# A change to a kernel

A Trainium2 kernel in raw Bass. Each change is traced through the code before it is run; then its result is given, and at the end why.

## The inputs

From the reference program:

~~~python
D_MODEL = 1024
BATCH = 1
SEQ = 1024
DEPTH = 1
POOL_WINDOWS = (2, 4, 8, 16)
POOL_GROUPS = len(POOL_WINDOWS)
POOL_WIDTH = D_MODEL
POOL_GROUP_DIM = POOL_WIDTH // POOL_GROUPS
SSM_EXPAND = 2
SSM_INNER = SSM_EXPAND * D_MODEL
SSM_HEAD_DIM = 64
SSM_HEADS = SSM_INNER // SSM_HEAD_DIM
SSM_GROUPS = 8
SSM_HEADS_PER_GROUP = SSM_HEADS // SSM_GROUPS
SSM_STATE = 128
SSM_CONV = 4
SSM_CHUNK = 128
SSM_CONV_DIM = SSM_INNER + 2 * SSM_GROUPS * SSM_STATE
SSM_NORM_GROUP = SSM_INNER // SSM_GROUPS
N_BRANCHES = 2
SPLITS = (
    POOL_WIDTH,
    POOL_WIDTH + SSM_INNER,
    POOL_WIDTH + SSM_INNER + SSM_CONV_DIM,
    POOL_WIDTH + SSM_INNER + SSM_CONV_DIM + SSM_HEADS,
    POOL_WIDTH + SSM_INNER + SSM_CONV_DIM + SSM_HEADS + D_MODEL,
)
IN_COLS = POOL_WIDTH + SSM_INNER + SSM_CONV_DIM + SSM_HEADS + N_BRANCHES * D_MODEL
PEER_HEADS = 8
PEER_KEYS = 128
PEER_EXPERTS = PEER_KEYS * PEER_KEYS
PEER_QUERY = 256
PEER_HALF = PEER_QUERY // 2
PEER_TOPK = 16
def setup_inputs(seed: int = 0) -> dict:
    key = jax.random.key(seed)
    ks = jax.random.split(key, 20)
    f32 = jnp.float32
    nrm = lambda k, shape, scale: jax.random.normal(k, shape, f32) * scale
    dt0 = jnp.exp(jax.random.uniform(ks[6], (DEPTH, SSM_HEADS), f32)
                  * (math.log(0.1) - math.log(0.001)) + math.log(0.001))
    return {
        "x": nrm(ks[0], (BATCH, SEQ, D_MODEL), 1.0),
        "w_in": nrm(ks[1], (DEPTH, D_MODEL, IN_COLS), D_MODEL ** -0.5),
        "pool_w": nrm(ks[2], (DEPTH, POOL_GROUPS, POOL_GROUP_DIM, POOL_GROUP_DIM), POOL_GROUP_DIM ** -0.5),
        "pool_scale": 1.0 + nrm(ks[3], (DEPTH, POOL_WIDTH), 0.02),
        "conv_w": nrm(ks[4], (DEPTH, SSM_CONV, SSM_CONV_DIM), SSM_CONV ** -0.5),
        "conv_b": nrm(ks[5], (DEPTH, SSM_CONV_DIM), 0.02),
        "dt_bias": dt0 + jnp.log(-jnp.expm1(-dt0)),
        "a_log": jnp.log(jax.random.uniform(ks[7], (DEPTH, SSM_HEADS), f32, 1.0, 16.0)),
        "d_skip": 1.0 + nrm(ks[8], (DEPTH, SSM_HEADS), 0.02),
        "ssm_norm_w": 1.0 + nrm(ks[9], (DEPTH, SSM_INNER), 0.02),
        "ssm_out": nrm(ks[10], (DEPTH, SSM_INNER, D_MODEL), SSM_INNER ** -0.5),
        "w_out": nrm(ks[11], (DEPTH, D_MODEL, D_MODEL), D_MODEL ** -0.5 * DN_BETA),
        "ln1_g": 1.0 + nrm(ks[12], (DEPTH, D_MODEL), 0.02),
        "ln1_b": nrm(ks[13], (DEPTH, D_MODEL), 0.02),
        "w_q": nrm(ks[14], (DEPTH, D_MODEL, PEER_HEADS * PEER_QUERY), D_MODEL ** -0.5),
        "sub_keys": nrm(ks[15], (DEPTH, 2, PEER_KEYS, PEER_HALF), PEER_HALF ** -0.5),
        "expert_u": nrm(ks[16], (DEPTH, PEER_EXPERTS, D_MODEL), D_MODEL ** -0.5),
        "expert_v": nrm(ks[17], (DEPTH, PEER_EXPERTS, D_MODEL), DN_BETA),
        "ln2_g": 1.0 + nrm(ks[18], (DEPTH, D_MODEL), 0.02),
        "ln2_b": nrm(ks[19], (DEPTH, D_MODEL), 0.02),
    }
def setup_inputs(seed=0):
    import zlib
    import numpy as np
    out = dict(_drawn_inputs(seed))
    spreads = {}
    factors = {'pool_scale': 3.237, 'd_skip': 3.517, 'ssm_norm_w': 2.791, 'ln2_g': 2.907, 'ln2_b': 2.842}
    for name, (base, spread) in spreads.items():
        noise = np.random.default_rng([zlib.crc32(name.encode()), seed]).standard_normal(out[name].shape)
        drawn = base * np.exp(spread * noise) if base else spread * noise
        out[name] = __import__('jax').numpy.asarray(drawn.astype(out[name].dtype))
    for name, factor in factors.items():
        out[name] = (out[name] * factor).astype(out[name].dtype)
    return out
~~~

## The kernel

This version passes the check below. Parts that the changes do not touch are left out, as marked.

~~~python
from contextlib import ExitStack
import concourse.bass as bass
from concourse import mybir
ALU = mybir.AluOpType
ACT = mybir.ActivationFunctionType
AX = mybir.AxisListType
F32 = mybir.dt.float32
U32 = mybir.dt.uint32
ds = bass.ds
P = 128
SEQ = 1024
D = 1024
KD = D // P
T = 256
NT = T // P
NC = SEQ // T
# ... lines 17 to 19 left out
HEADS = 32
HD = 64
GROUPS = 8
HG = HEADS // GROUPS
GW = HG * HD
TAPS = 4
PH = 8
KEYS = 128
TOPK = 16
UNITS = NT * PH
# ... lines 30 to 34 left out
RING = 4
# ... lines 36 to 46 stand in the diff
        def sb(name, shape, dt=F32):
            return ctx.enter_context(nc.sbuf_tensor(name, shape, dt))
        def pb(name):
            return ctx.enter_context(nc.psum_tensor(name, [P, 512], F32))
        def sem(name):
# ... lines 52 to 61 stand in the diff
        wdt_s = sb("wdt_s", [P, KD, HEADS])
# ... lines 63 to 65 left out
        cw = sb("cw", [P, AJ * 4 * 2, TAPS])
        cbias = sb("cbias", [P, AJ * 4 * 2])
        psc = sb("psc", [P, KD])
        nw = sb("nw", [P, INNER // P])
# ... lines 70 to 80 stand in the diff
        xtok = early[:, 4 * T:4 * T + NT * 512].rearrange("p (t c) -> p t c", t=NT)
        hT = early[:, :].rearrange("p (k t) -> p k t", k=KD)
        BT, CT = sb("BT", [P, 2, T]), sb("CT", [P, 2, T])
        btok = sb("btok", [P, NT, 256])
        zy = sb("zy", [P, 2 * NT * 512])
        zs = zy[:, 0:NT * 512].rearrange("p (t c) -> p t c", t=NT)
        yg = zy[:, NT * 512:].rearrange("p (t c) -> p t c", t=NT)
# ... lines 88 to 105 stand in the diff
        nacum, eacum, dst, cdec = (sb(n, [P, NTH]) for n in ("nacum", "eacum", "dst", "cdec"))
# ... lines 107 to 132 left out
        idxp, gatep = sb("idxp", [P, UNITS + 1, TOPK], U32), sb("gatep", [P, UNITS, TOPK])
        hp = sb("hp", [P, NT, D])
        icur = [sb(f"icur{b}", [P, TOPK], U32) for b in range(2)]
# ... lines 136 to 141 stand in the diff
        const_made = sem("const_made")
        dve_ready = sem("dve_ready")
        a_made = sem("a_made")
        w_ready = [sem(f"w_ready{r}") for r in range(RING)]
        block_done = sem("block_done")
        xt_ready = sem("xt_ready")
        pw_ready = sem("pw_ready")
        xres_ready = sem("xres_ready")
# ... lines 150 to 162 stand in the diff
        pair_merged = sem("pair_merged")
        ln1_var, ln1_std, h_ready = sem("ln1_var"), sem("ln1_std"), sem("h_ready")
        topk_done = sem("topk_done")
# ... lines 166 to 178 stand in the diff
            return ap.unsqueeze(len(s)).to_broadcast(s + [n])
        def heads(table, t, j, gg):
            return table[:, ds(t * HEADS + j * 2 * HG + gg * HG, HG)]
        def weave(slots, front, per_slot=1):
# ... lines 183 to 187 left out
        def emptied(eng, c, m):
            eng.wait_ge(main_free, c * MAINS + m + BANKS)
        def unturned(eng, c, m):
            eng.wait_ge(turn_free, c * TURNS + m + BANKS)
        block = ctx.enter_context(nc.Block())
        @block.sync
        def _(sp):
# ... lines 195 to 207 left out
            def load_xt(c):
                sp.dma_start(xT[:, :, :], xt[:, :, ds(c * T, T)]).then_inc(xt_ready, 16)
# ... lines 210 to 216 stand in the diff
                with sp.Fori(0, 2) as m:
                    load_blocks(c, BA + m * 4)
                sp.wait_ge(turn_ready, c * TURNS + AJ * TA + TURNED)
                sp.dma_start(xres, x[ds(c * T, T), :].rearrange("(t p) d -> p t d", p=P)).then_inc(xres_ready, 16)
                with sp.Fori(0, 4) as m:
                    load_blocks(c, BA + 8 + m * 4)
# ... lines 223 to 228 left out
        def _(pool):
# ... lines 230 to 238 left out
            pool.affine_select(out=mask[:, :, :], in_=mask[:, :, :], compare_op=ALU.is_ge, fill=NEG, base=0,
                               pattern=[[0, HG], [1, P]], channel_multiplier=-1).then_inc(const_made, 1)
            pool.iota(iota[:, :], pattern=[[1, NCAND]], base=0, channel_multiplier=0,
                      allow_small_or_imprecise_dtypes=True).then_inc(const_made, 1)
# ... lines 243 to 258 stand in the diff
                                                    ).then_inc(row_ready[k % ROWS], 16)
        @block.tensor
        def _(pe):
            def block_in(c, turns, n):
                pe.wait_ge(w_ready[n % RING], (c * (BLOCKS // RING) + turns + n // RING + 1) * 16)
                return ring[n % RING]
            def bank(c, m, n):
                pe.wait_ge(main_free, c * MAINS + m + n + 1)
                return main[n % 2]
            def turn_bank(c, m, n):
                pe.wait_ge(turn_free, c * TURNS + m + n + 1)
                return turn[n % 2]
# ... lines 271 to 282 left out
            def dt_stage(c):
                pe.wait_ge(st_used, c * 4 * AJ + STATE)
                for t in range(NT):
                    for k in range(KD):
                        last = pe.matmul(stbank[:, 256 + t * HEADS:256 + (t + 1) * HEADS], xT[:, k, t * P:(t + 1) * P],
                                         wdt_s[:, k, :], start=(k == 0), stop=(k == KD - 1))
                last.then_inc(dt_proj, 1)
                pe.wait_ge(adt_ready, c + 1)
                pe.matmul(stbank[:, 320:320 + NTH], upper[:, :], adt[:, :], start=True, stop=True)
# ... lines 292 to 302 stand in the diff
                    last = pe.matmul(lbank[:, h * P:(h + 1) * P],
# ... lines 304 to 306 left out
            def scan_outputs(c, j, s):
                t, gg = s // 2, s % 2
# ... lines 309 to 318 left out
                last.then_inc(y_ready, 1)
# ... lines 320 to 343 stand in the diff
                                                BT[:, ct, t * P:(t + 1) * P], ident[:, :])
# ... lines 345 to 358 stand in the diff
                            scan_scores(c, j, s + 1)
# ... lines 360 to 373 stand in the diff
                    lo, hi = block_in(c, BA // RING, 3 * q + 1), block_in(c, BA // RING, 3 * q + 2)
                    dst_ = bank(c, AJ * MA, 2 * q + 1)
                    for ct in range(2):
                        for k in range(2 * KD):
# ... lines 378 to 383 stand in the diff
                    dst_ = bank(c, AJ * MA + MC, n)
                    tokens(dst_, w, merged).then_inc(block_done, 1)
                pe.wait_ge(h_ready, c + 1)
                for n in range(4):
                    dst_ = turn_bank(c, AJ * TA, n)
                    for ct in range(2):
                        for t in range(NT):
# ... lines 391 to 397 stand in the diff
                        channels(dst_, w, hT).then_inc(block_done, 1)
# ... lines 399 to 409 left out
                    for hh in range(4):
                        if hh < 3:
                            query(hh + 1)
# ... lines 413 to 423 stand in the diff
                act.wait_ge(block_done, c * BLOCKS + blocks + RING)
                return main[m % 2]
            def turned(c, m, n):
# ... lines 427 to 443 stand in the diff
                act.wait_ge(dt_u, c + 1)
                act.activation(dtl[:, :], dtu[:, :], ACT.Ln).then_inc(dt_ln, 1)
                act.wait_ge(dec_in, c + 1)
                act.activation(dst[:, :], dst[:, :], ACT.Exp)
# ... lines 448 to 463 stand in the diff
                src = filled(c, j * 8 + 7, 6)[:, :].rearrange("p (a t) -> p a t", a=2)
                tail = ptail[:, ds(j * 2, 2), :]
                act.copy(praw[:, :, HALO:], src).then_inc(main_free, 1)
                act.copy(praw[:, :, 0:HALO], tail)
                act.drain()
                act.copy(tail, praw[:, :, T:T + HALO]).then_inc(pool_raw, 1)
            def front_a3(c, j):
# ... lines 471 to 493 stand in the diff
                act.wait_ge(rms_in, c * AJ + j + 1)
                act.activation(rms[:, :], rms[:, :], ACT.Sqrt).then_inc(rms_sqrt, 1)
                act.wait_ge(rms_rstd, c * AJ + j + 1)
                for s in range(4):
                    y = yg[:, s // 2, (s % 2) * GW:(s % 2 + 1) * GW]
# ... lines 499 to 505 stand in the diff
                                              scale=nw[:, ds(k, 1)])
                    last.then_inc(turn_free, 1)
            def front_pair(c, q):
                if q >= 2:
                    act.wait_ge(pair_merged, c * 4 + q - 1)
                flat = lexp[:, q % 2, :, :].rearrange("p a b -> p (a b)")
                act.activation(flat, filled(c, BA + 3 * q + 1, 0)[:, :], ACT.Sigmoid).then_inc(main_free, 1)
                flat = mm[:, q % 2, :, :].rearrange("p a b -> p (a b)")
                act.copy(flat, filled(c, BA + 3 * q + 3, 1)[:, :]).then_inc(main_free, 1)
            def front_w(c):
                for n in range(4):
                    src = filled(c, BA + BC + n + 1, n)[:, :].rearrange("p (t n) -> p t n", t=NT)
                    act.copy(hf[:, :, n * 256:(n + 1) * 256], src).then_inc(main_free, 1)
                act.wait_ge(ln1_var, c + 1)
                act.activation(lstd[:, :], lstd[:, :], ACT.Sqrt).then_inc(ln1_std, 1)
                for n in range(4):
                    src = turned(c, AJ * TA, n)[:, :].rearrange("p (a t) -> p a t", a=2)
                    act.copy(hT[:, 2 * n:2 * n + 2, :], src).then_inc(turn_free, 1)
            def front_d(c, i, half):
# ... lines 525 to 541 left out
                elif half == 3:
# ... lines 543 to 550 stand in the diff
                act.wait_ge(out_ready, c * NT + t + 1)
                act.dma_start(out[ds(c * T + t * P, P), :], acc[:, :]).then_inc(out_done, 16)
            def superchunk(cf, cp):
                if cf is not None:
                    front_dt(cf)
                with act.Fori(0, AJ) as j:
                    if cf is not None:
                        front_a1(cf, j)
                    if cp is not None:
# ... lines 560 to 570 stand in the diff
                    if cf is not None:
                        front_pair(cf, 2 * i)
                    if cp is not None:
# ... lines 574 to 584 stand in the diff
                            front_d(cf, i, 2 * b)
                        if cp is not None:
# ... lines 587 to 599 stand in the diff
            superchunk(0, None)
# ... lines 601 to 605 left out
        def _(dve):
            def front_dt(c):
# ... lines 608 to 637 left out
                dve.tensor_tensor(dst[:, :], stbank[:, 384:384 + NTH], nacum[:, :], ALU.add).then_inc(dec_in, 1)
# ... lines 639 to 662 stand in the diff
                src, dst_, reach = praw, psa, 1
                for w in range(4):
# ... lines 665 to 689 left out
# ... lines 690 to 696 stand in the diff
                t, gg = s // 2, s % 2
                n = c * 4 * AJ + j * 4 + s
                xv = xtok[:, t, gg * GW:(gg + 1) * GW].rearrange("p (h d) -> p h d", h=HG)
                dve.tensor_tensor(xd[:, s % 2, :].rearrange("p (h d) -> p h d", h=HG), xv,
                                  spread(heads(dt_, t, j, gg), HD), ALU.mult)
# ... lines 702 to 711 stand in the diff
# ... lines 712 to 736 left out
            def rms_scale(c, j):
                dve.drain()
                dve.tensor_scalar(rms[:, :], rms[:, :], 1.0 / GW, EPS, ALU.mult, ALU.add).then_inc(rms_in, 1)
                yield
# ... lines 741 to 759 stand in the diff
# ... lines 760 to 764 left out
            def front_pair(c, q):
                g = lexp[:, q % 2, :, :].rearrange("p a b -> p (a b)")
                m = mm[:, q % 2, :, :].rearrange("p a b -> p (a b)")
                dst_ = mflat[:, q * 512:(q + 1) * 512]
                emptied(dve, c, AJ * MA + 2 * q + 2)
                dve.tensor_tensor(m, m, g, ALU.mult)
                dve.drain()
                dve.tensor_tensor(dst_, dst_, m, ALU.add).then_inc(pair_merged, 1)
                yield
# ... lines 774 to 881 left out
            def front_d(c, i, quarter):
                if quarter < 2:
                    yield from side_topk(c, i, 2 * quarter)
                    yield from side_topk(c, i, 2 * quarter + 1)
                elif quarter == 2:
                    yield from candidates()
                else:
                    yield from choose(c, i)
            def take_over():
                dve.tensor_copy(idxp[:, 0:UNITS, :], idxf[:, :, :])
# ... lines 892 to 898 stand in the diff
                    dve.wait_ge(row_ready[k % ROWS], (c * UNITS * 4 + u * 4 + k // ROWS + 1) * 16)
                    r = rows[k % ROWS][:, :]
                    last = dve.tensor_tensor_reduce(r, r, hp[:, t, :], 1.0, 0.0, ALU.mult, ALU.add, hdot[:, b, k:k + 1])
                    last.then_inc(row_free, 1)
# ... lines 903 to 910 stand in the diff
                                             in1=acc[:, :], op0=ALU.mult, op1=ALU.add).then_inc(row_free, 1)
                    yield
            def start_tile(c, t):
# ... lines 914 to 919 stand in the diff
# ... lines 920 to 931 left out
            def none():
                return iter(())
            def superchunk(cf, cp, first=False):
# ... lines 935 to 939 left out
                if e:
# ... lines 941 to 967 stand in the diff
                    if e:
                        dve.tensor_copy(idxp[:, UNITS, :], idxf[:, 0, :])
# ... lines 970 to 986 stand in the diff
# ... lines 987 to 1058 left out
~~~

## The check

Each version is built for the chip and then run in the instruction-level simulator with its race detector on. The run must end, and the outputs must be finite and agree with the reference within bounds. A version can fail by a data race, a semaphore race, a deadlock, NaN or inf, wrong values, a read of memory that it has not written, or a refusal by the build. The simulator fills memory that was never written with NaN and refuses most reads of bytes that still belong to an earlier tile. The race detector takes semaphore waits and drains, with what follows from them, as order. Queue order serves between TensorE's matmuls and transposes, except in the row-tile case below; on another engine it does not order a compute instruction's write after an earlier compute instruction's read, whatever the distance. It also counts as data races, when nothing orders them, two engines on one PSUM bank and 32-partition quadrant, reads included; two matmuls from different row tiles of one tiling mode into one bank and quadrant; and two Pool instructions in which different Q7 cores both read or both write the same 16 partitions, the cores being counted from each operand's start partition. A wait on an engine's compute instruction covers its earlier compute instructions. Most reads of SBUF or PSUM bytes last written under another tensor's name are refused, padding included.

## Change 1, to the kernel above

~~~diff
--- before.py
+++ after.py
@@ -36,11 +36,12 @@
 AJ = 4
 BA, BC, BW, BD = 8 * AJ, 12, 4, 8
 BLOCKS = BA + BC + BW + BD
-MA, MC, MW, MD = 8, 8, 4, 8
+MA, MC, MW, MD = 12, 8, 4, 8
 MAINS = AJ * MA + MC + MW + MD
-TA, TW, TD = 6, 4, 8
+TA, TW, TD = 12, 4, 8
 TURNS = AJ * TA + TW + TD
 ROWS = 8
+VPE = 4
 def build(nc, x, xt, wblocks, wdt, poolw, pscale, convw, convb, dtb, alog, dskip, normw,
           ln1g, ln1b, ln2g, ln2b, subkt, eu, ev, out):
     with ExitStack() as ctx:
@@ -52,10 +53,9 @@
             return ctx.enter_context(nc.semaphore(name))
         main = pb("main0"), pb("main1")
         turn = pb("turn0"), pb("turn1")
-        lbank = pb("lbank")
-        cbbank = pb("cbbank")
         ybank = pb("ybank")
         stbank = pb("stbank")
+        vbank = pb("vbank0"), pb("vbank1")
         ring = [sb(f"ring{r}", [P, KD, 256]) for r in range(RING)]
         xT = sb("xT", [P, KD, T])
         pw = sb("pw", [P, 2, 256])
@@ -70,11 +70,13 @@
         dtb_s, a_s, dsk = sb("dtb_s", [P, HEADS]), sb("a_s", [P, HEADS]), sb("dsk", [P, HEADS])
         ident, upper, ones = sb("ident", [P, P]), sb("upper", [P, P]), sb("ones", [P, P])
         mask = sb("mask", [P, HG, P])
+        zeros = sb("zeros", [P, P])
         iota = sb("iota", [P, NCAND])
         pcoef = sb("pcoef", [P, 4, 4])
         pfix = sb("pfix", [P, 4, 16])
         craw = sb("craw", [P, 2, 2, 3 + T])
-        cout = sb("cout", [P, 2, 2, T])
+        cdiag = sb("cdiag", [P, 2, TAPS, P])
+        cbs = cdiag[:, 0, :, :]
         ctail = sb("ctail", [P, AJ * 4 * 2, 3])
         early = sb("early", [P, 2 * KD * P])
         xs = early[:, 0:4 * T].rearrange("p (c t) -> p c t", c=4)
@@ -88,18 +90,18 @@
         xres = zy[:, :].rearrange("p (t c) -> p t c", t=NT)
         praw = sb("praw", [P, 2, HALO + T])
         ptail = sb("ptail", [P, KD, HALO])
-        pooled = sb("pooled", [P, 2, T])
         merged = sb("merged", [P, KD, T])
         state = sb("state", [P, INNER])
         lexp = sb("lexp", [P, 2, HG, P])
         gps, asb = (lexp[:, b, :, :].rearrange("p h l -> p (h l)").rearrange("p (a t) -> p a t", a=2) for b in range(2))
+        pooled = asb
         mm = sb("mm", [P, 2, HG, P])
         scr = sb("scr", [P, 4 * (HALO + T)])
         psa, psb = (scr[:, a * 2 * (HALO + T):(a + 1) * 2 * (HALO + T)].rearrange("p (a t) -> p a t", a=2) for a in range(2))
         xd, xdd = (scr[:, a * 2 * GW:(a + 1) * 2 * GW].rearrange("p (b n) -> p b n", b=2) for a in range(2))
         yt1, yt2 = sb("yt1", [P, GW]), sb("yt2", [P, GW])
         NTH = NT * HEADS
-        dtv, dte, dtu, dtl = sb("dtv", [P, NTH]), sb("dte", [P, NTH]), sb("dtu", [P, NTH]), sb("dtl", [P, NTH])
+        dtv, dte, dtu, dtl = (yt2[:, a * NTH:(a + 1) * NTH] for a in range(4))
         dt_ = sb("dt_", [P, NTH])
         adt = sb("adt", [P, NTH])
         adtc = sb("adtc", [P, NT, 2 * HG])
@@ -136,6 +138,7 @@
         hdot, hgel, hact = (sb(n, [P, 2, TOPK]) for n in ("hdot", "hgel", "hact"))
         rows = [sb(f"rows{r}", [P, D]) for r in range(ROWS)]
         acc = sb("acc", [P, D])
+        vdiag = sb("vdiag", [P, VPE, P])
         pstats, pmv = sb("pstats", [P, 2, 6]), sb("pmv", [P, 2])
         pstd, prst = sb("pstd", [P, 1]), sb("prst", [P, 1])
         const_dma = sem("const_dma")
@@ -150,13 +153,13 @@
         main_free = sem("main_free")
         turn_ready = sem("turn_ready")
         turn_free = sem("turn_free")
-        conv_raw, conv_out, conv_act = sem("conv_raw"), sem("conv_out"), sem("conv_act")
+        conv_raw = sem("conv_raw")
         pool_raw, pool_done = sem("pool_raw"), sem("pool_done")
         dt_proj, dt_abs, dt_exp, dt_u, dt_ln = (sem(n) for n in ("dt_proj", "dt_abs", "dt_exp", "dt_u", "dt_ln"))
         adt_ready, acum_ready, dec_in, dec_ready = (sem(n) for n in ("adt_ready", "acum_ready", "dec_in", "dec_ready"))
         adtc_ready = sem("adtc_ready")
-        l_ready, lexp_ready = sem("l_ready"), sem("lexp_ready")
-        cb_ready, m_done = sem("cb_ready"), sem("m_done")
+        l_ready = sem("l_ready")
+        m_done = sem("m_done")
         y_ready, y_free, st_ready, st_used = sem("y_ready"), sem("y_free"), sem("st_ready"), sem("st_used")
         rms_in, rms_sqrt, rms_rstd = sem("rms_in"), sem("rms_sqrt"), sem("rms_rstd")
         yn_ready = sem("yn_ready")
@@ -166,13 +169,14 @@
         sm_in, sm_exp = sem("sm_in"), sem("sm_exp")
         idx_ready = sem("idx_ready")
         row_ready = [sem(f"row_ready{r}") for r in range(ROWS)]
-        row_free = sem("row_free")
+        row_free, row_free_pe = sem("row_free"), sem("row_free_pe")
+        hact_ready, vdiag_ready, vsum_read = sem("hact_ready"), sem("vdiag_ready"), sem("vsum_read")
         gelu_ready = sem("gelu_ready")
         ln2_var, ln2_std, out_ready, out_done = (sem(n) for n in ("ln2_var", "ln2_std", "out_ready", "out_done"))
         BANKS = 2
-        CONV = 2
-        TURNED = 3
-        LEXP = STATE = 1
+        TURNED = 5
+        STATE = 1
+        UROWS = 2 * TOPK - VPE
         NCONST = 12
         def spread(ap, n):
             s = list(ap.shape)
@@ -210,7 +214,7 @@
             def superchunk(c):
                 with sp.Fori(0, AJ) as j:
                     load_blocks(c, j * 8)
-                    sp.wait_ge(turn_ready, c * TURNS + (j - 1) * TA + 4 + TURNED)
+                    sp.wait_ge(turn_ready, c * TURNS + (j - 1) * TA + 8 + TURNED)
                     sp.dma_start(pw[:, :, :], poolw[ds(j, 1), :, :, :].rearrange("o p k n -> (o p) k n")
                                  ).then_inc(pw_ready, 16)
                     load_blocks(c, j * 8 + 4)
@@ -243,16 +247,19 @@
             for w in range(4):
                 pool.iota(pfix[:, w, :], pattern=[[1, 16]], base=1, channel_multiplier=0,
                           allow_small_or_imprecise_dtypes=True).then_inc(const_made, 1)
-            count = pool.alloc_register("gathers_issued")
-            pool.reg_mov(count, 1)
+            by_dve, by_pe = pool.alloc_register("rows_by_dve"), pool.alloc_register("rows_by_pe")
+            pool.reg_mov(by_dve, 1)
+            pool.reg_mov(by_pe, 1)
             with pool.Fori(0, NC * UNITS // 2) as pair:
                 for b in range(2):
                     for table in (eu, ev):
                         for k in range(TOPK):
+                            after_pe = table is eu and ROWS - VPE <= k < ROWS
+                            count, used = (by_pe, row_free_pe) if after_pe else (by_dve, row_free)
                             n = pool.snap(count)
                             if table is eu and k == 0:
                                 pool.wait_ge(idx_ready, pair * 2 + b + 1)
-                            pool.wait_ge(row_free, n)
+                            pool.wait_ge(used, n)
                             pool.reg_add(count, count, 1)
                             pool.indirect_dma_start(rows[k % ROWS][:, :], None, table,
                                                     bass.IndirectOffsetOnAxis(ap=icur[b][:, k:k + 1], axis=0)
@@ -292,11 +299,7 @@
                 pe.matmul(stbank[:, 384:384 + NTH], ones[:, :], adt[:, :], start=True, stop=True).then_inc(acum_ready, 1)
             def scan_scores(c, j, s):
                 t, gg = s // 2, s % 2
-                n = c * 4 * AJ + j * 4 + s
-                pe.wait_ge(m_done, n + 2)
-                pe.matmul(cbbank[:, 0:P], BT[:, gg, t * P:(t + 1) * P], CT[:, gg, t * P:(t + 1) * P],
-                          start=True, stop=True).then_inc(cb_ready, 1)
-                pe.wait_ge(lexp_ready, n + LEXP)
+                lbank = bank(c, j * MA, 8 + s)
                 pe.matmul(lbank[:, :], ident[:, :], mask[:, :, :].rearrange("p h l -> p (h l)"), start=True, stop=False,
                           skip_group_check=True)
                 for h in range(HG):
@@ -320,24 +323,45 @@
                 pe.wait_ge(st_used, n + STATE)
                 pe.matmul(stbank[:, 0:GW], btok[:, t, gg * P:(gg + 1) * P], xdd[:, s % 2, :],
                           start=True, stop=True).then_inc(st_ready, 1)
-            def front(c):
-                pe.wait_ge(xt_ready, (c + 1) * 16)
-                dt_stage(c)
-                with pe.Fori(0, AJ) as j:
-                    for n in range(8):
-                        w = block_in(c, j * (8 // RING), n)
-                        dst_ = bank(c, j * MA, n)
-                        last = (tokens if n in (4, 5) else channels)(dst_, w, xT)
-                        last.then_inc(block_done, 1)
-                    conv0 = c * 4 * AJ + j * 4 + CONV
-                    pe.wait_ge(conv_act, conv0 + 2)
+            def convolve(c, j, n):
+                pe.wait_ge(conv_raw, c * 4 * AJ + j * 4 + n + 1)
+                dst_ = turn_bank(c, j * TA, n)
+                for ct in range(2):
+                    for k in range(TAPS):
+                        last = pe.matmul(dst_[:, ct * T:(ct + 1) * T], cdiag[:, ct, k, :], craw[:, n % 2, ct, k:k + T],
+                                         start=(k == 0), stop=(k == TAPS - 1))
+                last.then_inc(turn_ready, 1)
+            def open_sums(c, t):
+                pe.wait_ge(vsum_read, c * NT + t + 1)
+                for half in range(2):
+                    pe.matmul(vbank[half][:, :], zeros[:, :], mask[:, :, :].rearrange("p h l -> p (h l)"),
+                              start=True, stop=False, skip_group_check=True)
+            def sums(c, u, b):
+                for i in range(VPE):
+                    k = TOPK - VPE + i
+                    pe.wait_ge(vdiag_ready, (c * UNITS + u) * VPE + i + 1)
+                    pe.wait_ge(row_ready[k % ROWS], (c * UNITS * 4 + u * 4 + 2 + k // ROWS + 1) * 16)
+                    for half in range(2):
+                        last = pe.matmul(vbank[half][:, :], vdiag[:, i, :], rows[k % ROWS][:, half * 512:(half + 1) * 512],
+                                         start=False, stop=False, skip_group_check=True)
+                    last.then_inc(row_free_pe, 1)
+            def front_a1(c, j):
+                for n in range(8):
+                    w = block_in(c, j * (8 // RING), n)
+                    dst_ = bank(c, j * MA, n)
+                    last = (tokens if n in (4, 5) else channels)(dst_, w, xT)
+                    last.then_inc(block_done, 1)
+                    if 1 <= n <= 4:
+                        convolve(c, j, n - 1)
+            def front_a3(c, j):
+                    unturned(pe, c, j * TA + 2)
                     for t in range(NT):
-                        dst_ = turn_bank(c, j * TA, t)
+                        dst_ = turn_bank(c, j * TA, 4 + t)
                         for ct in range(4):
                             last = pe.transpose(dst_[:, ct * P:(ct + 1) * P], xs[:, ct, t * P:(t + 1) * P], ident[:, :])
                         last.then_inc(turn_ready, 1)
-                    pe.wait_ge(conv_act, conv0 + 4)
-                    dst_ = turn_bank(c, j * TA, 2)
+                    unturned(pe, c, j * TA + 4)
+                    dst_ = turn_bank(c, j * TA, 6)
                     for t in range(NT):
                         for ct in range(2):
                             last = pe.transpose(dst_[:, t * 256 + ct * P:t * 256 + (ct + 1) * P],
@@ -345,14 +369,20 @@
                     last.then_inc(turn_ready, 1)
                     pe.wait_ge(pw_ready, (c * AJ + j + 1) * 16)
                     pe.wait_ge(pool_done, c * AJ + j + 1)
-                    dst_ = turn_bank(c, j * TA, 3)
+                    dst_ = turn_bank(c, j * TA, 7)
                     for ct in range(2):
                         for k in range(2):
                             last = pe.matmul(dst_[:, ct * T:(ct + 1) * T], pw[:, k, ct * P:(ct + 1) * P],
                                              pooled[:, k, :], start=(k == 0), stop=(k == 1))
                     last.then_inc(turn_ready, 1)
+                    for t in range(NT):
+                        dst_ = turn_bank(c, j * TA, 8 + t)
+                        for gg in range(2):
+                            last = pe.matmul(dst_[:, gg * P:(gg + 1) * P], BT[:, gg, t * P:(t + 1) * P],
+                                             CT[:, gg, t * P:(t + 1) * P], start=True, stop=True)
+                        last.then_inc(turn_ready, 1)
                     pe.wait_ge(adtc_ready, c * AJ + j + 1)
-                    unturned(pe, c, j * TA + 3)
+                    unturned(pe, c, j * TA + 7)
                     scan_scores(c, j, 0)
                     for s in range(4):
                         if s < 3:
@@ -360,14 +390,15 @@
                         scan_outputs(c, j, s)
                     pe.wait_ge(yn_ready, c * AJ + j + 1)
                     for gg in range(2):
-                        dst_ = turn_bank(c, j * TA, 4 + gg)
+                        dst_ = turn_bank(c, j * TA, 10 + gg)
                         for ct in range(2):
                             for t in range(NT):
                                 last = pe.transpose(dst_[:, ct * T + t * P:ct * T + (t + 1) * P],
                                                     yg[:, t, gg * GW + ct * P:gg * GW + (ct + 1) * P], ident[:, :])
                         last.then_inc(turn_ready, 1)
-                unturned(pe, c, AJ * TA)
-                for q in range(4):
+            def front_pair(c, q):
+                    if q == 0:
+                        unturned(pe, c, AJ * TA)
                     w = block_in(c, BA // RING, 3 * q)
                     dst_ = bank(c, AJ * MA, 2 * q)
                     channels(dst_, w, xT).then_inc(block_done, 1)
@@ -378,6 +409,7 @@
                             last = pe.matmul(dst_[:, ct * T:(ct + 1) * T], (lo, hi)[k // KD][:, k % KD, ct * P:(ct + 1) * P],
                                              yT[:, k, :], start=(k == 0), stop=(k == 2 * KD - 1))
                     last.then_inc(block_done, 2)
+            def front_w(c):
                 pe.wait_ge(pair_merged, (c + 1) * 4)
                 for n in range(4):
                     w = block_in(c, (BA + BC) // RING, n)
@@ -391,7 +423,7 @@
                             last = pe.transpose(dst_[:, ct * T + t * P:ct * T + (t + 1) * P],
                                                 hf[:, t, (2 * n + ct) * P:(2 * n + ct + 1) * P], ident[:, :])
                     last.then_inc(turn_ready, 1)
-                with pe.Fori(0, 2) as i:
+            def front_d(c, i):
                     def query(hh):
                         w = block_in(c, (BA + BC + BW) // RING + i, hh)
                         dst_ = bank(c, AJ * MA + MC + MW + i * 4, hh)
@@ -413,11 +445,49 @@
                         score(hh)
             pe.sem_inc(block_done, RING)
             pe.sem_inc(turn_ready, TURNED)
+            pe.sem_inc(row_free_pe, VPE)
             pe.wait_ge(const_dma, 16 * NCONST)
             pe.wait_ge(const_made, 11)
             pe.wait_ge(dve_ready, 1)
-            with pe.Fori(0, NC) as c:
-                front(c)
+            def superchunk(cf, cp):
+                f, e = cf is not None, cp is not None
+                if f:
+                    pe.wait_ge(xt_ready, (cf + 1) * 16)
+                    dt_stage(cf)
+                if e:
+                    open_sums(cp, 0)
+                with pe.Fori(0, AJ) as j:
+                    if f:
+                        front_a1(cf, j)
+                    if e:
+                        sums(cp, j * 2, 0)
+                    if f:
+                        front_a3(cf, j)
+                    if e:
+                        sums(cp, j * 2 + 1, 1)
+                if e:
+                    open_sums(cp, 1)
+                for i in range(2):
+                    if f:
+                        front_pair(cf, 2 * i)
+                        front_pair(cf, 2 * i + 1)
+                    if e:
+                        sums(cp, 8 + i, i)
+                if f:
+                    front_w(cf)
+                if e:
+                    sums(cp, 10, 0)
+                    sums(cp, 11, 1)
+                with pe.Fori(0, 2) as i:
+                    if f:
+                        front_d(cf, i)
+                    if e:
+                        for b in range(2):
+                            sums(cp, 12 + i * 2 + b, b)
+            superchunk(0, None)
+            with pe.Fori(0, NC - 1) as c:
+                superchunk(c + 1, c)
+            superchunk(None, NC - 1)
         @block.scalar
         def _(act):
             def filled(c, blocks, m):
@@ -427,17 +497,25 @@
                 act.wait_ge(turn_ready, c * TURNS + m + n + 1 + TURNED)
                 return turn[n % 2]
             def silu_conv(c, j, n):
-                act.wait_ge(conv_out, c * 4 * AJ + j * 4 + n + 1 + CONV)
+                src = turned(c, j * TA, n)
                 dst_ = (xs[:, 0:2, :], xs[:, 2:4, :], BT[:, :, :], CT[:, :, :])[n]
-                act.activation(dst_, cout[:, n % 2, :, :], ACT.Silu).then_inc(conv_act, 1)
+                for ct in range(2):
+                    last = act.activation(dst_[:, ct, :], src[:, ct * T:(ct + 1) * T], ACT.Silu,
+                                          bias=cbias[:, ds(j * 8 + n * 2 + ct, 1)])
+                last.then_inc(turn_free, 1)
+            def conv_weights(c, j, n):
+                for ct in range(2):
+                    for k in range(TAPS):
+                        last = act.activation(cdiag[:, ct, k, :], ident[:, :], ACT.Copy,
+                                              scale=cw[:, ds(j * 8 + n * 2 + ct, 1), k:k + 1].rearrange("p a b -> p (a b)"))
+                last.then_inc(conv_raw, 1)
             def raw_conv(c, j, n):
                 src = filled(c, j * 8 + n + 1, n)[:, :].rearrange("p (a t) -> p a t", a=2)
-                act.wait_ge(conv_out, c * 4 * AJ + j * 4 + n + 1)
                 tail = ctail[:, ds(j * 8 + n * 2, 2), :]
                 act.copy(craw[:, n % 2, :, 3:3 + T], src).then_inc(main_free, 1)
                 act.copy(craw[:, n % 2, :, 0:3], tail)
                 act.drain()
-                act.copy(tail, craw[:, n % 2, :, T:T + 3]).then_inc(conv_raw, 1)
+                act.copy(tail, craw[:, n % 2, :, T:T + 3])
             def front_dt(c):
                 act.wait_ge(dt_abs, c + 1)
                 act.activation(dte[:, :], dte[:, :], ACT.Exp).then_inc(dt_exp, 1)
@@ -448,16 +526,15 @@
                 act.activation(eacum[:, :], stbank[:, 320:320 + NTH], ACT.Exp)
                 act.activation(cdec[:, :], stbank[:, 384:384 + NTH], ACT.Exp).then_inc(dec_ready, 1)
             def front_a1(c, j):
-                raw_conv(c, j, 0)
-                raw_conv(c, j, 1)
-                silu_conv(c, j, 0)
-                raw_conv(c, j, 2)
-                silu_conv(c, j, 1)
-                raw_conv(c, j, 3)
+                for n in range(4):
+                    raw_conv(c, j, n)
+                    if n > 0:
+                        silu_conv(c, j, n - 1)
+                    conv_weights(c, j, n)
             def front_a2(c, j):
-                silu_conv(c, j, 2)
-                silu_conv(c, j, 3)
                 for n in (4, 5):
+                    if n == 5:
+                        silu_conv(c, j, 3)
                     src = filled(c, j * 8 + n + 1, n)[:, :].rearrange("p (t n) -> p t n", t=NT)
                     last = act.activation(zs[:, :, (n - 4) * 256:(n - 3) * 256], src, ACT.Silu)
                     last.then_inc(main_free, 1)
@@ -471,23 +548,27 @@
                 src = filled(c, j * 8 + 8, 7)[:, :].rearrange("p (a t) -> p a t", a=2)
                 act.activation(gps, src, ACT.Sigmoid).then_inc(main_free, 1)
                 for t in range(NT):
-                    act.copy(xtok[:, t, :], turned(c, j * TA, t)[:, :]).then_inc(turn_free, 1)
-                act.copy(btok[:, :, :], turned(c, j * TA, 2)[:, :].rearrange("p (t n) -> p t n", t=NT)
+                    act.copy(xtok[:, t, :], turned(c, j * TA, 4 + t)[:, :]).then_inc(turn_free, 1)
+                act.copy(btok[:, :, :], turned(c, j * TA, 6)[:, :].rearrange("p (t n) -> p t n", t=NT)
                          ).then_inc(turn_free, 1)
-                src = turned(c, j * TA, 3)
+                src = turned(c, j * TA, 7)
                 for ct in range(2):
                     last = act.activation(asb[:, ct, :], src[:, ct * T:(ct + 1) * T], ACT.Copy,
                                           scale=psc[:, ds(j * 2 + ct, 1)])
                 last.then_inc(turn_free, 1)
+                for t in range(NT):
+                    act.copy(cbs[:, 2 * t:2 * t + 2, :],
+                             turned(c, j * TA, 8 + t)[:, 0:2 * P].rearrange("p (g l) -> p g l", g=2)).then_inc(turn_free, 1)
             def decays(c, j, s):
                 n = c * 4 * AJ + j * 4 + s
                 act.wait_ge(l_ready, n + 1)
                 act.wait_ge(m_done, n + 1)
                 t, gg = s // 2, s % 2
+                lbank = main[s % 2]
                 for h in range(HG):
                     last = act.activation(lexp[:, s % 2, h, :], lbank[:, h * P:(h + 1) * P], ACT.Exp,
                                           bias=nacum[:, ds(t * HEADS + j * 2 * HG + gg * HG + h, 1)])
-                last.then_inc(lexp_ready, 1)
+                last.then_inc(main_free, 1)
             def front_a4(c, j):
                 for s in range(4):
                     decays(c, j, s)
@@ -499,7 +580,7 @@
                     last = act.activation(y, y, ACT.Copy, scale=rmsr[:, s:s + 1])
                 last.then_inc(yn_ready, 1)
                 for gg in range(2):
-                    src = turned(c, j * TA, 4 + gg)
+                    src = turned(c, j * TA, 10 + gg)
                     for ct in range(2):
                         k = j * 4 + gg * 2 + ct
                         last = act.activation(yT[:, ds(k, 1), :], src[:, ct * T:(ct + 1) * T].unsqueeze(1), ACT.Copy,
@@ -543,8 +624,14 @@
                     act.wait_ge(sm_in, c * 2 + i + 1)
                     act.activation(bex, bex, ACT.Exp).then_inc(sm_exp, 1)
             def gelu(c, u, b):
-                act.wait_ge(row_free, (c * UNITS + u) * 2 * TOPK + TOPK + ROWS)
+                act.wait_ge(row_free, (c * UNITS + u) * UROWS + TOPK + ROWS - VPE)
                 act.activation(hgel[:, b, :], hdot[:, b, :], ACT.Gelu).then_inc(gelu_ready, 1)
+            def gates(c, u, b):
+                act.wait_ge(hact_ready, c * UNITS + u + 1)
+                act.wait_ge(row_free_pe, (c * UNITS + u) * VPE + VPE)
+                for i in range(VPE):
+                    k = TOPK - VPE + i
+                    act.activation(vdiag[:, i, :], ident[:, :], ACT.Copy, scale=hact[:, b, k:k + 1]).then_inc(vdiag_ready, 1)
             def finish_tile(c, t):
                 act.wait_ge(ln2_var, c * NT + t + 1)
                 act.activation(pstd[:, :], pstd[:, :], ACT.Sqrt).then_inc(ln2_std, 1)
@@ -560,11 +647,16 @@
                         gelu(cp, j * 2, 0)
                     if cf is not None:
                         front_a2(cf, j)
+                    if cp is not None:
+                        gates(cp, j * 2, 0)
+                    if cf is not None:
                         front_a3(cf, j)
                     if cp is not None:
                         gelu(cp, j * 2 + 1, 1)
                     if cf is not None:
                         front_a4(cf, j)
+                    if cp is not None:
+                        gates(cp, j * 2 + 1, 1)
                 if cp is not None:
                     finish_tile(cp, 0)
                 for i in range(2):
@@ -574,11 +666,14 @@
                         gelu(cp, 8 + i, i)
                     if cf is not None:
                         front_pair(cf, 2 * i + 1)
+                    if cp is not None:
+                        gates(cp, 8 + i, i)
                 if cf is not None:
                     front_w(cf)
                 if cp is not None:
-                    gelu(cp, 10, 0)
-                    gelu(cp, 11, 1)
+                    for b in range(2):
+                        gelu(cp, 10 + b, b)
+                        gates(cp, 10 + b, b)
                 with act.Fori(0, 2) as i:
                     for b in range(2):
                         if cf is not None:
@@ -587,13 +682,13 @@
                             gelu(cp, 12 + i * 2 + b, b)
                         if cf is not None:
                             front_d(cf, i, 2 * b + 1)
+                        if cp is not None:
+                            gates(cp, 12 + i * 2 + b, b)
                 if cp is not None:
                     finish_tile(cp, 1)
             act.dma_start(lnb2[:, :], ln2b.to_broadcast([P, D])).then_inc(out_done, 16)
             act.sem_inc(main_free, BANKS)
             act.sem_inc(turn_free, BANKS)
-            act.sem_inc(lexp_ready, LEXP)
-            act.sem_inc(conv_act, CONV)
             act.wait_ge(const_dma, 16 * NCONST)
             act.activation(a_s[:, :], a_s[:, :], ACT.Exp).then_inc(a_made, 1)
             act.wait_ge(dve_ready, 1)
@@ -639,24 +734,6 @@
                 dve.wait_ge(dec_ready, c + 1)
                 dve.tensor_tensor(dst[:, :], dst[:, :], dt_[:, :], ALU.mult)
                 dve.drain()
-            def conv(c, j, n):
-                k0 = c * 4 * AJ + j * 4 + n
-                dve.wait_ge(conv_raw, k0 + 1)
-                dve.wait_ge(conv_act, k0 + 1)
-                for k in range(TAPS):
-                    for ct in range(2):
-                        col = j * 8 + n * 2 + ct
-                        src, o = craw[:, n % 2, ct, k:k + T], cout[:, n % 2, ct, :]
-                        wk = cw[:, ds(col, 1), k:k + 1].rearrange("p a b -> p (a b)")
-                        if k == 0:
-                            last = dve.tensor_scalar(o, src, wk, cbias[:, ds(col, 1)], ALU.mult, ALU.add)
-                        else:
-                            last = dve.scalar_tensor_tensor(out=o, in0=src, scalar=wk, in1=o, op0=ALU.mult, op1=ALU.add)
-                    if k < TAPS - 1:
-                        dve.drain()
-                        yield
-                last.then_inc(conv_out, 1)
-                yield
             def pooling(c, j, first):
                 dve.wait_ge(pool_raw, c * AJ + j + 1)
                 E = HALO + T
@@ -690,7 +767,7 @@
                     src, dst_, reach = dst_, (psb if dst_ is psa else psa), 2 * reach
                     yield
             def merge_pool(c, j):
-                unturned(dve, c, j * TA + 4)
+                unturned(dve, c, j * TA + 8)
                 dve.tensor_tensor(merged[:, ds(j * 2, 2), :], asb, gps, ALU.mult)
                 yield
             def scan_pre(c, j, s):
@@ -702,10 +779,9 @@
                 dve.tensor_tensor(xdd[:, s % 2, :].rearrange("p (h d) -> p h d", h=HG), xv,
                                   spread(heads(dst, t, j, gg), HD), ALU.mult)
                 yield
-                dve.wait_ge(cb_ready, n + 1)
-                dve.wait_ge(lexp_ready, n + 1 + LEXP)
+                emptied(dve, c, j * MA + 8 + s + 1)
                 dve.tensor_tensor(mm[:, s % 2, :, :], lexp[:, s % 2, :, :],
-                                  cbbank[:, 0:P].unsqueeze(1).to_broadcast([P, HG, P]), ALU.mult).then_inc(m_done, 1)
+                                  cbs[:, s, :].unsqueeze(1).to_broadcast([P, HG, P]), ALU.mult).then_inc(m_done, 1)
                 yield
             def scan_post(c, j, s):
                 t, gg = s // 2, s % 2
@@ -741,19 +817,12 @@
                 dve.wait_ge(rms_sqrt, c * AJ + j + 1)
                 dve.reciprocal(rmsr[:, :], rms[:, :]).then_inc(rms_rstd, 1)
                 yield
-            def front_a1(c, j):
-                yield from conv(c, j, 0)
-                yield from conv(c, j, 1)
-            def front_a2(c, j, first):
-                yield from conv(c, j, 2)
-                yield from conv(c, j, 3)
-                yield from pooling(c, j, first)
             def front_a3(c, j):
                 yield from merge_pool(c, j)
                 for t in range(NT):
                     last = dve.tensor_copy(adtc[:, t, :], adt[:, ds(t * HEADS + j * 2 * HG, 2 * HG)])
                 last.then_inc(adtc_ready, 1)
-                unturned(dve, c, j * TA + 3)
+                unturned(dve, c, j * TA + 7)
                 emptied(dve, c, j * MA + 6)
             def front_a4(c, j):
                 yield from scan_pre(c, j, 0)
@@ -892,7 +961,8 @@
                 dve.tensor_copy(gatep[:, :, :], gatef[:, :, :])
                 dve.tensor_copy(hp[:, :, :], hf[:, :, :])
                 dve.drain()
-            def next_indices(u, b):
+            def next_indices(c, u, b):
+                dve.wait_ge(row_free_pe, (c * UNITS + u) * VPE)
                 dve.tensor_copy(icur[b][:, :].unsqueeze(1), idxp[:, ds(u, 1), :]).then_inc(idx_ready, 1)
             def dots(c, t, u, b):
                 for k in range(TOPK):
@@ -903,8 +973,8 @@
                     yield
             def sums(c, u, b):
                 dve.wait_ge(gelu_ready, c * UNITS + u + 1)
-                dve.tensor_tensor(hact[:, b:b + 1, :], hgel[:, b:b + 1, :], gatep[:, ds(u, 1), :], ALU.mult)
-                for k in range(TOPK):
+                dve.tensor_tensor(hact[:, b:b + 1, :], hgel[:, b:b + 1, :], gatep[:, ds(u, 1), :], ALU.mult).then_inc(hact_ready, 1)
+                for k in range(TOPK - VPE):
                     dve.drain()
                     dve.wait_ge(row_ready[k % ROWS], (c * UNITS * 4 + u * 4 + 2 + k // ROWS + 1) * 16)
                     dve.scalar_tensor_tensor(out=acc[:, :], in0=rows[k % ROWS][:, :], scalar=hact[:, b, k:k + 1],
@@ -914,6 +984,12 @@
                 dve.wait_ge(out_done, (c * NT + t + 1) * 16)
                 dve.tensor_scalar(acc[:, :], hp[:, t, :], ALPHA, None, ALU.mult)
             def finish_tile(c, t):
+                dve.drain()
+                dve.wait_ge(row_free_pe, (c * UNITS + (t + 1) * PH) * VPE + VPE)
+                for half in range(2):
+                    o = acc[:, half * 512:(half + 1) * 512]
+                    last = dve.tensor_tensor(o, o, vbank[half][:, :], ALU.add)
+                last.then_inc(vsum_read, 1)
                 dve.drain()
                 for a in range(2):
                     dve.bn_stats(pstats[:, a, :], acc[:, a * 512:(a + 1) * 512])
@@ -941,27 +1017,27 @@
                     start_tile(cp, 0)
                 with dve.Fori(0, AJ) as j:
                     for b in range(2):
-                        a, z = ((front_a1(cf, j), front_a2(cf, j, first)) if b == 0
+                        a, z = ((none(), pooling(cf, j, first)) if b == 0
                                 else (front_a3(cf, j), front_a4(cf, j))) if f else (none(), none())
                         if e:
-                            next_indices(j * 2 + b + 1, 1 - b)
+                            next_indices(cp, j * 2 + b + 1, 1 - b)
                         weave(dots(cp, 0, j * 2 + b, b) if e else none(), a)
                         weave(sums(cp, j * 2 + b, b) if e else none(), z, 2 if b else 1)
                 if e:
                     finish_tile(cp, 0)
                 for i in range(2):
                     if e:
-                        next_indices(9 + i, 1 - i)
+                        next_indices(cp, 9 + i, 1 - i)
                     weave(dots(cp, 1, 8 + i, i) if e else none(), front_pair(cf, 2 * i) if f else none())
                     if e and i == 0:
                         start_tile(cp, 1)
                     weave(sums(cp, 8 + i, i) if e else none(), front_pair(cf, 2 * i + 1) if f else none())
                 if e:
-                    next_indices(11, 1)
+                    next_indices(cp, 11, 1)
                 weave(dots(cp, 1, 10, 0) if e else none(), front_w(cf) if f else none())
                 if e:
                     weave(sums(cp, 10, 0), none())
-                    next_indices(12, 0)
+                    next_indices(cp, 12, 0)
                     weave(dots(cp, 1, 11, 1), none())
                     weave(sums(cp, 11, 1), none())
                 with dve.Fori(0, 2) as i:
@@ -970,17 +1046,18 @@
                         dve.drain()
                     for b in range(2):
                         if e:
-                            next_indices(13 + i * 2 + b, 1 - b)
+                            next_indices(cp, 13 + i * 2 + b, 1 - b)
                         weave(dots(cp, 1, 12 + i * 2 + b, b) if e else none(), front_d(cf, i, 2 * b) if f else none())
                         weave(sums(cp, 12 + i * 2 + b, b) if e else none(), front_d(cf, i, 2 * b + 1) if f else none())
                 if e:
                     finish_tile(cp, 1)
-            dve.sem_inc(conv_out, CONV)
             dve.sem_inc(m_done, 2)
             dve.sem_inc(y_free, 1)
             dve.sem_inc(st_used, STATE)
             dve.sem_inc(topk_done, 2)
-            dve.sem_inc(row_free, ROWS)
+            dve.sem_inc(row_free, ROWS - VPE)
+            dve.sem_inc(vsum_read, 1)
+            dve.memset(zeros[:, :], 0.0)
             dve.memset(pcoef[:, :, :], 0.0)
             dve.memset(ctail[:, :, :], 0.0)
             dve.memset(ptail[:, :, :], 0.0)
~~~

### Trace

1. The diff in order.
- Counts: `MA` 8→12, `TA` 6→12, `VPE = 4`.
- PSUM: `lbank` and `cbbank` go; `vbank0/1` come.
- SBUF: `zeros`, `cdiag` and `vdiag` are added; `cout` goes; `cbs` aliases `cdiag[:, 0]`, `pooled` aliases `asb`, and `dtv..dtl` alias `yt2`.
- Semaphores: `conv_out`, `conv_act`, `lexp_ready` and `cb_ready` go; `row_free_pe`, `hact_ready`, `vdiag_ready` and `vsum_read` come; `TURNED` 3→5, `UROWS = 28`.
- SP: the pw wait moves to offset 8.
- Pool: two gather counters.
- PE: convolution by diagonal matmuls, CB into turn banks, scores into main banks, `open_sums`/`sums`, new superchunk order.
- ACT: `conv_weights`, bias in Silu, CB copies, `gates`.
- DVE: `conv` removed, sums cut to 12 rows, `vbank` added in `finish_tile`.

2. Space. PSUM is main 2 + turn 2 + ybank + stbank + vbank 2 = 8 banks of 2 KiB, exactly the eight that the Trainium skill's PSUM page gives. Per-partition SBUF removed: cout 4096, pooled 2048, four dt tables 1024, giving 7168. Added: zeros 512, cdiag 4096, vdiag 2048, giving 6656. The total falls.

3. Turn counting. ACT frees 4 (silu) + 2 (xtok) + 1 (btok) + 1 (asb) + 2 (cbs) + 2 (yT) = 12 = `TA`; PE signals the same 12. `TURNS` is 60, even, so parity holds across chunks. `unturned(pe, c, j*TA + 2)` means silu 0 and 1 freed, so xs is complete; `+ 4` means BT and CT; `+ 7` means btok; DVE's `+ 8` means asb. SP at c=0, j=0 waits -12+8+5 = 1, met by the initial 5. At j=1 it waits 13, which is eight real signals, the pool matmul (index 7). Every literal agrees.

4. Main counting. Eight blocks plus four scores make 12, and `MAINS` is 68, even. Scores use index 8+s, bank s%2, and `decays` reads `main[s % 2]`. DVE `emptied(dve, c, j * MA + 8 + s + 1)` is met only after decays s. PE block 0 of j=1 waits main_free ≥ 13, so 11 real frees, so index 10 on that bank is read. No bank is shared while in use.

5. Is `cdiag` overwritten while PE reads it? ACT runs `raw_conv(n)`, `silu_conv(n-1)`, `conv_weights(n)`. The silu waits turn_ready of convolution n-1, which covers its reads of `cdiag` and `craw`. `craw[n%2]` at n=2 was read by convolution 0, and silu 0 preceded. For the next j, n=0 follows `silu_conv(c, j, 3)`. PE and ACT advance too: block n+1 comes before convolution n, so PE block 1, convolution 0 (after raw 0 and weights 0), block 2, convolution 1 and so on all have their producers earlier.

6. Does `cbs` collide with `cdiag[:, 0]`? The copies come after silu 3, so after PE's last read. DVE reads `cbs[:, s]` after decays s, which follows the copies on ACT. The next overwriter, `conv_weights(c, j+1, 0)`, follows ACT's wait on rms_in, which DVE raises after the four mm products and a drain. That line, `act.wait_ge(rms_in, c * AJ + j + 1)`, settles it.

7. `pooled = asb = lexp[1]`. DVE writes it in pooling after pool_raw; the former reader was DVE's s=3 product, before the rms drain, or front_pair's product, before its drain. PE reads it, then ACT writes asb after `turned(..., 7)`. gps lives in lexp[0], disjoint. Decays rewrite lexp only after l_ready, which PE gives after adtc_ready, which follows merge_pool on DVE.

8. `yt2` as dt tables: 4×64 = 256 = GW columns. DVE and ACT hand over through dt_abs, dt_exp, dt_u and dt_ln before the scan; scan reads of yt2 precede the rms drain. Part of `front_dt` and `scan_post` is left out, so other uses cannot be checked.

9. Gather counters. Per unit, DVE-gated gathers are eu 0–3, eu 8–15 and ev 0–15 = 28; DVE frees 16 dots + 12 sums = 28. Start 4: n=1..4 pass; n=5 (eu 8, slot 0) needs dot 0; n=21 (ev 8) needs 17 frees, sum 0; n=29 (next eu 0) needs 25, sum 8 which held slot 0. eu 4–7 follow PE: n=5 needs the first PE free, ev 12 in slot 4. The slots match. `gelu` waits 28U + 16 + 4, the sixteenth dot exactly.

10. Is `icur` rewritten under a gather? `next_indices(c, u, b)` waits U·4, of which 4 are initial, so units through u-2 are finished by PE. Unit u-2 was the previous user of that buffer. DVE's own rows are in its past.

11. vdiag and hact. `gates` waits `row_free_pe` ≥ 4U+4, hence all earlier units' matmuls done. hact[b] is rewritten at u+2 only after gelu_ready u+3, and ACT's gelu(u+2) follows gates(u). `ident` is newly read by ACT: the first read follows `filled`, whose real matmul came after PE's `pe.wait_ge(const_made, 11)`. The cw scale is a [P,1] operand, legal for an ACTIVATE.

12. vbank. Zero times `mask` opens both banks; `mask` already passes through ident's zeros, so its fill is finite or that product would be NaN. PE alone writes, with start=False afterwards, accumulating under written bits; no other matmul clears those banks. DVE waits (units through 8(t+1))·4+4, adds each half with one PSUM input, and raises vsum_read before the next open. acc has drains either side. The group is never stopped; the skill says `last_mm` has no effect. `zeros` is memset in the DVE prologue; the dve_ready increment line is left out.

13. Deadlock trial, middle trip. PE: a1(j), sums(2j), a3(j), sums(2j+1). sums(2j) needs gates(2j), after ACT a2, which needs only a1 blocks. It needs ev 12–15, gated by DVE sums 0–7; pooling woven there needs pool_raw from a2. DVE's dots(2j+1) at k=4 need PE sums(2j), before a3. sums(2j+1) waits gates after ACT a4, whose DVE work is woven into sums(2j+1) itself, not behind dots(2j+2). No cycle.

14. Later stages. dots(9) need PE sums(8), after pairs 0 and 1, where ACT has no pair_merged wait; pair 3 needs merges 0 and 1, past. front_w has all pairs merged. next_indices(14) needs PE sums(12), after all of PE front_d(0); DVE has by then run side_topk 0–3, consuming its four scores. ACT's halves 0 and 1 are left out, so that order rests on the printed DVE calls. finish_tile waits fit in both tiles, and open_sums(1) follows finish_tile(0).

15. Removed waits. mm's reuse had cb_ready behind PE outputs s-2; the new `emptied` passes through decays s, l_ready and scores s, issued after outputs s-2, so the order survives. Conv's drains are gone, but sums drain before every row.

16. Forecast: no fault found on the printed lines. The riskiest access is ACT's `conv_weights` over DVE's `cbs`, closed by the rms_in wait; next is PE's late use of gather indices, closed by the new wait in `next_indices`. Remaining doubt lies in left-out lines and the unstopped group. A pass is expected.

Verdict before the run: it passes the check (chance of passing: 82 in 100).

### Result

The version passed the check.

## Why change 1 passed

A near version failed with a data race:

~~~text
RaceCondition: Single-core race (core 0)
WRITE(icur0) without proper synchronization with prior op READ(icur0) that updates row_ready4 to 64, but this WRITE only waited on row_ready4 >= 48.
Prior Instruction I-738 :  PL DMACopy out=[dt.float32@rows4_set:[[1024, 128], [1, 1024]]] in=[dt.float32@ev_set:[[1024, 16384], [1, 1024]], dt.uint32@icur0_set+12:[[16, 128], [1, 1]], R[Pool_last_index_736]] queue=qPoolDynamic mode=Copy oob_is_err=True cce_op=AluOpType.bypass single_packet=False ant_dge_precooked=False  update:S[row_ready4]+=16
[cut]
~~~

From that version to this one:

~~~diff
--- before.py
+++ after.py
@@ -962,5 +962,6 @@
                 dve.tensor_copy(hp[:, :, :], hf[:, :, :])
                 dve.drain()
-            def next_indices(u, b):
+            def next_indices(c, u, b):
+                dve.wait_ge(row_free_pe, (c * UNITS + u) * VPE)
                 dve.tensor_copy(icur[b][:, :].unsqueeze(1), idxp[:, ds(u, 1), :]).then_inc(idx_ready, 1)
             def dots(c, t, u, b):
@@ -1020,5 +1021,5 @@
                                 else (front_a3(cf, j), front_a4(cf, j))) if f else (none(), none())
                         if e:
-                            next_indices(j * 2 + b + 1, 1 - b)
+                            next_indices(cp, j * 2 + b + 1, 1 - b)
                         weave(dots(cp, 0, j * 2 + b, b) if e else none(), a)
                         weave(sums(cp, j * 2 + b, b) if e else none(), z, 2 if b else 1)
@@ -1027,5 +1028,5 @@
                 for i in range(2):
                     if e:
-                        next_indices(9 + i, 1 - i)
+                        next_indices(cp, 9 + i, 1 - i)
                     weave(dots(cp, 1, 8 + i, i) if e else none(), front_pair(cf, 2 * i) if f else none())
                     if e and i == 0:
@@ -1033,9 +1034,9 @@
                     weave(sums(cp, 8 + i, i) if e else none(), front_pair(cf, 2 * i + 1) if f else none())
                 if e:
-                    next_indices(11, 1)
+                    next_indices(cp, 11, 1)
                 weave(dots(cp, 1, 10, 0) if e else none(), front_w(cf) if f else none())
                 if e:
                     weave(sums(cp, 10, 0), none())
-                    next_indices(12, 0)
+                    next_indices(cp, 12, 0)
                     weave(dots(cp, 1, 11, 1), none())
                     weave(sums(cp, 11, 1), none())
@@ -1046,5 +1047,5 @@
                     for b in range(2):
                         if e:
-                            next_indices(13 + i * 2 + b, 1 - b)
+                            next_indices(cp, 13 + i * 2 + b, 1 - b)
                         weave(dots(cp, 1, 12 + i * 2 + b, b) if e else none(), front_d(cf, i, 2 * b) if f else none())
                         weave(sums(cp, 12 + i * 2 + b, b) if e else none(), front_d(cf, i, 2 * b + 1) if f else none())
~~~

The easiest place to break was the gather index buffer `icur[b]`. `next_indices` for unit u overwrites the buffer that unit u-2's gathers read.

In the passing kernel, DVE's `sums` ran `for k in range(TOPK)`. It therefore waited for all sixteen `ev` gathers of u-2 before that write. Change 1 cuts the loop to `range(TOPK - VPE)`, and rows 12 to 15 go to PE.

The near version's message shows the gap. The read is `icur0_set+12` into `rows4_set`, raising `row_ready4` to 64: unit 0's `ev` gather k=12, the fourth on that slot. DVE had waited only to 48, its wait for k=4: (2+0+1)·16.

The added line closes it: `dve.wait_ge(row_free_pe, (c * UNITS + u) * VPE)`. For u=2 the value is 8. Four are initial, so unit 0's four PE frees are needed, and each follows PE's own wait for `row_ready` ≥ 64. The other hunks pass `c` in, so that later chunks count on.

The rule is the check's: semaphore waits, and what follows from them, are order. The Trainium skill agrees that data has landed only at the full increment. A chip run is not run.

The trace in hindsight. The forecast was right. Step 10 decided it: 4U with 4 initial leaves units through u-2 finished by PE.

False: step 13, "needs only a1 blocks". ACT's a2 also runs `silu_conv(c, j, 3)`, which waits for convolution 3; PE issues that inside its `front_a1`, so the conclusion stands. Step 16, "PE's late use of gather indices": PE reads rows; the Pool gather reads `icur`.

Gaps: step 13 omits that DVE already stops at `next_indices(cp, 2j+2)`, on PE's `sums(2j)`. Step 15's row drains do not run in `superchunk(0, None)`.

Steps 8, 12 and 14 leaned partly on left-out lines. The pass settles, for the simulator, their doubts about `yt2`, `zeros` and the unstopped group.

To carry over. When part of an engine's work moves to another engine, list the waits that left with it, and check every buffer whose reuse relied on them, index buffers read by gathers included.
